# A change to a kernel

A Trainium2 kernel in Tile. Each change is traced through the code before it is run; then its result is given, and at the end why.

## The inputs

From the reference program:

~~~python
D_MODEL = 2048
BATCH = 1
SEQ = 256
DEPTH = 1
N_META = 16
POOL_WIDTH = 1024
POOL_GROUPS = 4
POOL_WINDOWS = (2, 4, 8, 16)
POOL_GC = POOL_WIDTH // POOL_GROUPS
CONV_WIDTH = 1024
CONV_K = 3
N_BRANCH = 2
IN_COLS = POOL_WIDTH + 3 * CONV_WIDTH + N_BRANCH * D_MODEL
PEER_HEADS = 8
PEER_QDIM = 256
PEER_HALF = PEER_QDIM // 2
N_KEYS = 128
N_EXPERTS = N_KEYS * N_KEYS
PEER_TOPK = 16
PEER_BLOCK = 128
DN_ALPHA = (2.0 * DEPTH) ** 0.25
DN_BETA = (8.0 * DEPTH) ** -0.25
LN_EPS = 1e-5
kernel_name = "hybrid_pool_shortconv_peer_deepnorm_block"
_drawn_inputs = setup_inputs
def setup_inputs(seed: int = 0) -> dict:
    key = jax.random.key(seed)
    ks = jax.random.split(key, 24)
    f32 = jnp.float32
    L = DEPTH
    def nrm(k, shape, scale):
        return jax.random.normal(k, shape, f32) * scale
    return {
        "x": nrm(ks[0], (BATCH, SEQ, D_MODEL), 1.0),
        "meta_tokens": nrm(ks[1], (N_META, D_MODEL), 1.0),
        "ln_in_g": 1.0 + nrm(ks[2], (D_MODEL,), 0.02),
        "ln_in_b": nrm(ks[3], (D_MODEL,), 0.02),
        "w_in": nrm(ks[4], (L, D_MODEL, IN_COLS), D_MODEL ** -0.5),
        "pool_w": nrm(ks[5], (L, POOL_GROUPS, POOL_GC, POOL_GC), POOL_GC ** -0.5),
        "pool_scale": 1.0 + nrm(ks[6], (L, POOL_WIDTH), 0.02),
        "pool_proj": nrm(ks[7], (L, POOL_WIDTH, D_MODEL), POOL_WIDTH ** -0.5),
        "conv_w": nrm(ks[8], (L, CONV_K, 1, CONV_WIDTH), CONV_K ** -0.5),
        "conv_b": nrm(ks[9], (L, CONV_WIDTH), 0.02),
        "conv_proj": nrm(ks[10], (L, CONV_WIDTH, D_MODEL), CONV_WIDTH ** -0.5),
        "w_out": nrm(ks[11], (L, D_MODEL, D_MODEL), DN_BETA * D_MODEL ** -0.5),
        "ln1_g": 1.0 + nrm(ks[12], (L, D_MODEL), 0.02),
        "ln1_b": nrm(ks[13], (L, D_MODEL), 0.02),
        "peer_wq": nrm(ks[14], (L, D_MODEL, PEER_HEADS * PEER_QDIM), D_MODEL ** -0.5),
        "peer_keys_1": nrm(ks[15], (L, PEER_HEADS, N_KEYS, PEER_HALF), PEER_HALF ** -0.5),
        "peer_keys_2": nrm(ks[16], (L, PEER_HEADS, N_KEYS, PEER_HALF), PEER_HALF ** -0.5),
        "expert_u": nrm(ks[17], (L, N_EXPERTS, D_MODEL), D_MODEL ** -0.5),
        "expert_v": nrm(ks[18], (L, N_EXPERTS, D_MODEL), DN_BETA * PEER_HEADS ** -0.5),
        "ln2_g": 1.0 + nrm(ks[19], (L, D_MODEL), 0.02),
        "ln2_b": nrm(ks[20], (L, D_MODEL), 0.02),
    }
def setup_inputs(seed=0):
    import zlib
    import numpy as np
    out = dict(_drawn_inputs(seed))
    spreads = {}
    factors = {'meta_tokens': 3.034,
     'pool_scale': 6.683,
     'conv_b': 6.623,
     'ln2_g': 8.5,
     'ln2_b': 8.361,
     'ln_in_b': 3.259}
    for name, (base, spread) in spreads.items():
        noise = np.random.default_rng([zlib.crc32(name.encode()), seed]).standard_normal(out[name].shape)
        drawn = base * np.exp(spread * noise) if base else spread * noise
        out[name] = __import__('jax').numpy.asarray(drawn.astype(out[name].dtype))
    for name, factor in factors.items():
        out[name] = (out[name] * factor).astype(out[name].dtype)
    return out
~~~

## The kernel

This version passes the check below. Lines that stand in the diff are not repeated here, as marked.

~~~python
from contextlib import ExitStack
import concourse.bass as bass
import concourse.tile as tile
from concourse import mybir
from concourse._compat import with_exitstack
from concourse.masks import make_identity
F32 = mybir.dt.float32
F32R = mybir.dt.float32r
I32 = mybir.dt.int32
U32 = mybir.dt.uint32
AF = mybir.ActivationFunctionType
OP = mybir.AluOpType
AX = mybir.AxisListType
PSUM = bass.MemoryType.PSUM
P = 128
D = 2048
KD = D // P
T = 256
NT = T // P
META = 16
TT = T + META
WINDOWS = (2, 4, 8, 16)
NCH = 8
HEADS = 8
TOPK = 16
NKEY = 128
NCT = 2 * HEADS
ALPHA = 2.0 ** 0.25
EPS = 1e-5
LOWEST = -3.4e38
SEG = [(0, 16), (1, 8), (2, 5), (3, 4), (4, 3), (5, 2), (6, 2), (7, 2)]
# ... lines 32 to 51 stand in the diff
        nc.scalar.copy(hi, full)
        lo_part(lo, full, hi)
    def load(src, shape=None):
# ... lines 55 to 61 stand in the diff
            nc.scalar.copy(hi, raw[:, s])
            lo_part(lo, raw[:, s], hi, lo_eng)
            yield hi, lo
    def mm3(ps, whi, wlo, xhi, xlo, first, last):
# ... lines 66 to 71 stand in the diff
    ident = const.tile([P, P], F32, name="ident")
# ... lines 73 to 80 stand in the diff
        nc.gpsimd.tensor_tensor(r[:n], r[:n], neghalf[:n], op=OP.pow)
        return r
    def stats(st, src, c, n):
        nc.vector.bn_stats(out=st[:n, c, :], in_=src)
    def st_tile():
        return const.tile([P, 4, 6], F32, name="st", bufs=4)
    def mean_rstd(st, n):
        mv = const.tile([P, 2], F32, name="mv", bufs=4)
        nc.vector.bn_aggr(out=mv[:n], in_=st[:n])
# ... lines 90 to 99 stand in the diff
            for c in range(2):
                nc.sync.dma_start(res[:, t, c * 1024:(c + 1) * 1024],
                                  x[t * P:(t + 1) * P, c * 1024:(c + 1) * 1024])
        nc.sync.dma_start(sm, small)
        scale_c = sm[:, 0:8]
        conv_w = sm[:, 8:32].rearrange("p (k c) -> p k c", k=3)
        conv_b = sm[:, 32:40]
        g_in = sm[:, 40:56]
        b_in = sm[:, 56:72]
        make_identity(nc, ident)
        nc.gpsimd.iota(iota, pattern=[[1, P]], base=0, channel_multiplier=0,
                       allow_small_or_imprecise_dtypes=True)
        nc.gpsimd.memset(neghalf, -0.5)
        for src, n, in ((mt[:META], META), (res[:, 0], P), (res[:, 1], P)):
            st = st_tile()
            for c in range(4):
                stats(st, src[:, c * 512:(c + 1) * 512], c, n)
            mv, r = mean_rstd(st, n)
            normalize(nc.vector, src, src, mv, r, n)
        h_hi = pers.tile([P, KD, TT], F32R, name="h_hi")
        h_lo = pers.tile([P, KD, TT], F32R, name="h_lo")
        for k in range(KD):
            ps = ps_mm()
            ks = slice(k * P, (k + 1) * P)
            nc.tensor.transpose(ps[:, 0:META], mt[:META, ks], ident[:META, :META])
            for t in range(NT):
                nc.tensor.transpose(ps[:, META + t * P:META + (t + 1) * P], res[:, t, ks], ident)
            ht = a2.tile([P, TT], F32, name="ht", bufs=2)
            nc.scalar.activation(ht, ps[:, :TT], AF.Identity, bias=b_in[:, k:k + 1], scale=g_in[:, k:k + 1])
            nc.vector.tensor_copy(h_hi[:, k], ht)
            lo_part(h_lo[:, k], ht, h_hi[:, k])
        lg = lnp.tile([P, D], F32, name="lng")
        lb = lnp.tile([P, D], F32, name="lnb")
        wi = [0]
        def in_tile(cols0):
            ps = ps_mm()
# ... lines 136 to 142 stand in the diff
                    mm3(ps[:, :n], hi[:, cs], lo[:, cs], h_hi[:, k, cols0:], h_lo[:, k, cols0:],
                        k == 0, k == KD - 1)
            return ps[:, :n]
        ya_hi = a1.tile([P, NCH, T], F32R, name="ya_hi")
        ya_lo = a1.tile([P, NCH, T], F32R, name="ya_lo")
        yb_hi = a1.tile([P, NCH, T], F32R, name="yb_hi")
        yb_lo = a1.tile([P, NCH, T], F32R, name="yb_lo")
        pooled = {}
        for g, w in enumerate(WINDOWS):
            a = a2.tile([P, 2, TT], F32, name="a")
            for j in range(2):
                nc.scalar.copy(a[:, j], in_tile(0))
            prev, width = a, 1
            while width < w:
                cur = a2.tile([P, 2, TT], F32, name="win", bufs=2)
                lo_t = 2 * width - 1
                nc.vector.tensor_tensor(cur[:, :, lo_t:], prev[:, :, lo_t:],
                                        prev[:, :, lo_t - width:TT - width], op=OP.add)
                prev, width = cur, 2 * width
            po = a2.tile([P, 2, T], F32, name="po", bufs=1)
            nc.vector.scalar_tensor_tensor(po, prev[:, :, META:], 1.0 / w, a[:, :, META:],
                                           op0=OP.mult, op1=OP.subtract)
            p_hi = a2.tile([P, 2, T], F32R, name="p_hi", bufs=2)
            p_lo = a2.tile([P, 2, T], F32R, name="p_lo", bufs=2)
            split(p_hi, p_lo, po)
            pooled[g] = (p_hi, p_lo)
            if g == 0:
                praw = load(pool_w, lambda t: t.rearrange("p a b -> p (a b)"))
                bcast_row(lg, lin_g)
                bcast_row(lb, lin_b)
                for t in range(NT):
                    nc.gpsimd.tensor_tensor(res[:, t], res[:, t], lg, op=OP.mult)
# ... lines 175 to 181 stand in the diff
                        ps = ps_mm()
                        for ck in range(2):
                            o = (gg % 2) * 512 + ck * 256 + dt * P
                            mm3(ps[:, :T], hi[:, o:o + P], lo[:, o:o + P],
                                pooled[gg][0][:, ck], pooled[gg][1][:, ck], ck == 0, ck == 1)
                        n = gg * 2 + dt
                        y = a2.tile([P, T], F32, name="y")
                        nc.vector.tensor_scalar(y, ps[:, :T], scale_c[:, n:n + 1], None, op0=OP.mult)
                        split(ya_hi[:, n], ya_lo[:, n], y)
        for c in range(NCH):
            zh = a2.tile([P, TT], F32, name="zh", bufs=1)
            nc.scalar.copy(zh, in_tile(0))
            z = a2.tile([P, TT], F32, name="z", bufs=1)
            nc.vector.tensor_tensor(z, in_tile(0), zh, op=OP.mult)
            cv = a2.tile([P, T], F32, name="cv", bufs=1)
            nc.vector.tensor_scalar(cv, z[:, META - 2:TT - 2], conv_w[:, 0, c:c + 1], conv_b[:, c:c + 1],
                                    op0=OP.mult, op1=OP.add)
            for k in (1, 2):
                nc.vector.scalar_tensor_tensor(cv, z[:, META - 2 + k:TT - 2 + k], conv_w[:, k, c:c + 1], cv,
# ... lines 201 to 208 stand in the diff
            nc.scalar.activation(g0, in_tile(META), AF.Sigmoid)
# ... lines 210 to 216 stand in the diff
                    mm3(ps[:, :T], hi[:, cs], lo[:, cs], xh[:, k], xl[:, k], k == 0, k == NCH - 1)
                pss.append(ps)
            nc.vector.tensor_tensor(g0, pss[0][:, :T], g0, op=OP.mult)
            nc.vector.tensor_tensor(g1, pss[1][:, :T], g1, op=OP.mult)
            nc.vector.tensor_tensor(g0, g0, g1, op=OP.add)
# ... lines 222 to 350 stand in the diff
            ps = ps_mm()
            for i in range(3):
                nc.tensor.transpose(ps[:, i * P:(i + 1) * P], ijf[:, i], ident)
# ... lines 354 to 395 stand in the diff
                    mm3(ps[:, :T], hi[:, cs], lo[:, cs], x_hi[:, k, :T], x_lo[:, k, :T], k == 0, k == KD - 1)
            gl = gelp.tile([P, T], F32, name="gl")
# ... lines 398 to 417 stand in the diff
                    for t in range(NT):
                        ts = slice(t * P, (t + 1) * P)
                        for st_, mv_, lab in ((c_hi, hi, 0), (c_hi, lo, 1), (c_lo, hi, 2)):
                            for c in range(2):
                                cs = slice(c * 512, (c + 1) * 512)
                                nc.tensor.matmul(pss[t][c], st_[:, ts], mv_[:, cs],
                                                 start=first and lab == 0, stop=last and lab == 2)
            for t in range(NT):
# ... lines 426 to 453 stand in the diff
        bcast_row(lb2, ln2_b)
        for t in range(NT):
            st = st_tile()
            for c in range(4):
                stats(st, res[:, t, c * 512:(c + 1) * 512], c, P)
# ... lines 459 to 469 stand in the diff
    from concourse.bass_utils import run_bass_kernel_spmd as run
    def c(a):
        return np.ascontiguousarray(a)
    i = {k: np.asarray(v) for k, v in inputs.items()}
    w = i["w_in"][0].reshape(KD, P, 64, P).transpose(2, 1, 0, 3)
    order = list(range(8))
    for n in range(8):
        order += [8 + n, 24 + n, 16 + n]
    for n in range(16):
        order += [32 + n, 48 + n]
    w = c(w[order]).reshape(64, P, D)
    small = c(np.concatenate([
        i["pool_scale"][0].reshape(8, P).T,
        i["conv_w"][0, :, 0].reshape(3 * 8, P).T,
        i["conv_b"][0].reshape(8, P).T,
        i["ln_in_g"].reshape(KD, P).T,
        i["ln_in_b"].reshape(KD, P).T,
    ], axis=1))
    pool_w = c(i["pool_w"][0].reshape(4, 2, P, 256).transpose(2, 0, 1, 3)).reshape(P, D)
    def by_m(a):
        return a.reshape(8, P, KD, P).transpose(2, 1, 0, 3)
    projs = c(np.stack([by_m(i["pool_proj"][0]), by_m(i["conv_proj"][0])], axis=2)).reshape(KD, P, D)
# ... lines 492 to 498 stand in the diff
        "projs": projs, "w_out": by_chunk(i["w_out"][0]), "wq": by_chunk(i["peer_wq"][0]), "keys": keys,
        "eu": eu, "ev": c(i["expert_v"][0]),
        "ln1_g": c(i["ln1_g"][0]), "ln1_b": c(i["ln1_b"][0]),
        "ln2_g": c(i["ln2_g"][0]), "ln2_b": c(i["ln2_b"][0]),
        "lin_g": c(i["ln_in_g"]), "lin_b": c(i["ln_in_b"]),
    }
    nc = bacc.Bacc("TRN2", target_bir_lowering=False, num_devices=1, dynamic_dma_scratch_size=1024)
    args = {n: nc.dram_tensor(f"in_{n}", a.shape, mybir.dt.from_np(a.dtype), kind="ExternalInput").ap()
            for n, a in arrays.items()}
    out = nc.dram_tensor("out_y", (T, D), F32, kind="ExternalOutput").ap()
    with tile.TileContext(nc) as tc:
        block(tc, out=out, **args)
    r = run(nc, [{f"in_{n}": a for n, a in arrays.items()}], core_ids=[0])
    return r.results[0]["out_y"].reshape(1, T, D)
~~~

## The check

Each version is built for the chip and then run in the instruction-level simulator with its race detector on. The run must end, and the outputs must be finite and agree with the reference within bounds. A version can fail by a data race, a semaphore race, a deadlock, NaN or inf, wrong values, a read of memory that it has not written, or a refusal by the build. The simulator fills memory that was never written with NaN and refuses most reads of bytes that still belong to an earlier tile. Tile gives a tile its slot at its first write; tiles of one tag take their slots in the order in which the code first writes them, while other ready work may be reordered; a deadlock over slots is found when the kernel is built.

## Change 1, to the kernel above

~~~diff
--- before.py
+++ after.py
@@ -32,20 +32,23 @@
 NCAND = 50
 NB = 4
 NBLK = NKEY // NB
-LEAD = 4
-HALF_I = NKEY // 2
+LEAD = 18
+PIECES = (16, 48, 16, 48)
 @with_exitstack
 def block(ctx, tc, x, meta, w_in, small, pool_w, projs, w_out, wq, keys, eu, ev,
           ln1_g, ln1_b, ln2_g, ln2_b, lin_g, lin_b, out):
     nc = tc.nc
-    const = ctx.enter_context(tc.tile_pool(name="const", bufs=1))
-    pers = ctx.enter_context(tc.tile_pool(name="pers", bufs=1))
-    raws = ctx.enter_context(tc.tile_pool(name="raws", bufs=3))
-    parts = ctx.enter_context(tc.tile_pool(name="parts", bufs=3))
+    def pool(stack, name, bufs, side="left"):
+        return stack.enter_context(tc.tile_pool(name=name, bufs=bufs, side=side, reuse_waits="tile"))
+    const = pool(ctx, "const", 1)
+    pers = pool(ctx, "pers", 1)
+    raws = pool(ctx, "raws", 3)
     mm = ctx.enter_context(tc.tile_pool(name="mm", bufs=4, space=PSUM))
     accp = ctx.enter_context(tc.tile_pool(name="accp", bufs=1, space=PSUM))
     def ps_mm():
         return mm.tile([P, 512], F32, name="mm")
+    def ps_acc(t, c):
+        return accp.tile([P, 512], F32, name=f"acc{t}{c}")
     def lo_part(lo, full, hi, eng=None):
         (eng or nc.vector).tensor_tensor(lo, full, hi.bitcast(F32), op=OP.subtract)
     def split(hi, lo, full):
@@ -55,7 +58,7 @@
         t = raws.tile([P, 2, 1024], F32, name="raw")
         nc.sync.dma_start(t if shape is None else shape(t), src)
         return t
-    def halves(raw, lo_eng=None):
+    def halves(parts, raw, lo_eng=None):
         for s in range(2):
             hi = parts.tile([P, 1024], F32R, name="whi")
             lo = parts.tile([P, 1024], F32R, name="wlo")
@@ -66,6 +69,10 @@
         nc.tensor.matmul(ps, whi, xhi, start=first, stop=False)
         nc.tensor.matmul(ps, whi, xlo, start=False, stop=False)
         nc.tensor.matmul(ps, wlo, xhi, start=False, stop=last)
+    def mm3x(ps, xhi, xlo, whi, wlo, first, last):
+        nc.tensor.matmul(ps, xhi, whi, start=first, stop=False)
+        nc.tensor.matmul(ps, xhi, wlo, start=False, stop=False)
+        nc.tensor.matmul(ps, xlo, whi, start=False, stop=last)
     def bcast_row(t, src):
         nc.sync.dma_start(t, bass.AP(tensor=src.tensor, offset=src.offset, ap=[[0, P], [1, D]]))
     res = pers.tile([P, NT, D], F32, name="res")
@@ -73,8 +80,10 @@
     iota = const.tile([P, P], F32, name="iota")
     neghalf = const.tile([P, 1], F32, name="neghalf")
     sm = const.tile([P, 72], F32, name="sm")
-    keys_hi = const.tile([P, NCT, NKEY], F32R, name="keys_hi")
-    keys_lo = const.tile([P, NCT, NKEY], F32R, name="keys_lo")
+    i_T = const.tile([P, T], F32, name="i_T")
+    j_T = const.tile([P, T], F32, name="j_T")
+    g_hiT = const.tile([P, T], F32, name="g_hiT")
+    g_loT = const.tile([P, T], F32, name="g_loT")
     def rstd_of(mv, n):
         r = const.tile([P, 1], F32, name="rstd", bufs=4)
         nc.vector.tensor_scalar(r[:n], mv[:n, 1:2], EPS, None, op0=OP.add)
@@ -90,10 +99,14 @@
         return mv, rstd_of(mv, n)
     def normalize(eng, dst, src, mv, r, n):
         eng.tensor_scalar(dst, src, mv[:n, 0:1], r[:n], op0=OP.subtract, op1=OP.mult)
+    p_ln = ExitStack()
+    lnp = pool(p_ln, "lnp", 1, "right")
+    p_m = ExitStack()
+    mp = pool(p_m, "mp", 1, "right")
     with ExitStack() as pa:
-        lnp = pa.enter_context(tc.tile_pool(name="lnp", bufs=1))
-        a1 = pa.enter_context(tc.tile_pool(name="a1", bufs=1))
-        a2 = pa.enter_context(tc.tile_pool(name="a2", bufs=1))
+        parts = pool(pa, "parts", 3)
+        a1 = pool(pa, "a1", 1)
+        a2 = pool(pa, "a2", 1)
         mt = lnp.tile([P, D], F32, name="lng")
         nc.sync.dma_start(mt[:META], meta)
         for t in range(NT):
@@ -136,7 +149,7 @@
             n = TT - cols0
             raw = load(w_in[wi[0]], lambda t: t.rearrange("p a b -> p (a b)"))
             wi[0] += 1
-            for s, (hi, lo) in enumerate(halves(raw)):
+            for s, (hi, lo) in enumerate(halves(parts, raw)):
                 for kk in range(8):
                     k = s * 8 + kk
                     cs = slice(kk * P, (kk + 1) * P)
@@ -175,7 +188,7 @@
                     nc.gpsimd.tensor_tensor(res[:, t], res[:, t], lb, op=OP.add)
             if g % 2 == 1:
                 if g == 1:
-                    pw = halves(praw)
+                    pw = halves(parts, praw)
                 hi, lo = next(pw)
                 for gg in (g - 1, g):
                     for dt in range(2):
@@ -201,8 +214,8 @@
                                                op0=OP.mult, op1=OP.add)
             nc.vector.tensor_tensor(cv, in_tile(META), cv, op=OP.mult)
             split(yb_hi[:, c], yb_lo[:, c], cv)
-        m_hi = a1.tile([P, KD, T], F32R, name="m_hi")
-        m_lo = a1.tile([P, KD, T], F32R, name="m_lo")
+        m_hi = mp.tile([P, KD, T], F32R, name="m_hi")
+        m_lo = mp.tile([P, KD, T], F32R, name="m_lo")
         for m in range(KD):
             praw = load(projs[m], lambda t: t.rearrange("p a b -> p (a b)"))
             g0 = a2.tile([P, T], F32, name="g0", bufs=2)
@@ -210,7 +223,7 @@
             g1 = a2.tile([P, T], F32, name="g1", bufs=2)
             nc.scalar.activation(g1, in_tile(META), AF.Sigmoid)
             pss = []
-            for (hi, lo), (xh, xl) in zip(halves(praw), ((ya_hi, ya_lo), (yb_hi, yb_lo))):
+            for (hi, lo), (xh, xl) in zip(halves(parts, praw), ((ya_hi, ya_lo), (yb_hi, yb_lo))):
                 ps = ps_mm()
                 for k in range(NCH):
                     cs = slice(k * P, (k + 1) * P)
@@ -222,129 +235,141 @@
             split(m_hi[:, m], m_lo[:, m], g0)
         bcast_row(lg, ln1_g)
         bcast_row(lb, ln1_b)
-        def row_major(weights, c, t, xh, xl, ps):
+    with ExitStack() as pw:
+        parts = pool(pw, "parts", 8 + 2)
+        def two_tiles(weights, xh, xl, lo_engs, done):
+            kept, ps = [], {}
+            def use(t, n):
+                c, s = divmod(n, 8)
+                if s == 0:
+                    ps[t] = ps_acc(t, c % 2)
+                hi, lo = kept[n]
+                ts = slice(t * P, (t + 1) * P)
+                for kk in range(2):
+                    k = s * 2 + kk
+                    cs = slice(kk * 512, (kk + 1) * 512)
+                    mm3x(ps[t], xh[:, k, ts], xl[:, k, ts], hi[:, cs], lo[:, cs], k == 0, k == KD - 1)
+                if s == 7:
+                    done(t, c, ps[t])
+            for n in range(32 + 8):
+                if n < 32:
+                    if n % 2 == 0:
+                        raw = load(weights[n // 8, n % 8 // 2], lambda v: v.rearrange("p a b -> p (a b)"))
+                        gen = halves(parts, raw, lo_engs(n))
+                    kept.append(next(gen))
+                    use(0, n)
+                if n >= 8:
+                    use(1, n - 8)
+        st1 = [st_tile(), st_tile()]
+        x_hi = pers.tile([P, KD, TT], F32R, name="h_hi")
+        x_lo = pers.tile([P, KD, TT], F32R, name="h_lo")
+        def out_done(t, c, ps):
+            cs = slice(c * 512, (c + 1) * 512)
+            nc.vector.scalar_tensor_tensor(res[:, t, cs], res[:, t, cs], ALPHA, ps, op0=OP.mult, op1=OP.add)
+            stats(st1[t], res[:, t, cs], c, P)
+            if c < 3:
+                return
+            mv, r = mean_rstd(st1[t], P)
+            ts = slice(t * P, (t + 1) * P)
             for q in range(4):
-                raw = load(weights[c, q], lambda v: v.rearrange("p a b -> p (a b)"))
-                for s, (hi, lo) in enumerate(halves(raw)):
-                    for kk in range(2):
-                        k = q * 4 + s * 2 + kk
-                        cs = slice(kk * 512, (kk + 1) * 512)
-                        ts = slice(t * P, (t + 1) * P)
-                        mm3x(ps, xh[:, k, ts], xl[:, k, ts], hi[:, cs], lo[:, cs], k == 0, k == KD - 1)
-        def mm3x(ps, xh, xl, hi, lo, first, last):
-            nc.tensor.matmul(ps, xh, hi, start=first, stop=False)
-            nc.tensor.matmul(ps, xh, lo, start=False, stop=False)
-            nc.tensor.matmul(ps, xl, hi, start=False, stop=last)
-        for t in range(NT):
-            st = st_tile()
-            for c in range(4):
-                ps = ps_mm()
-                row_major(w_out, c, t, m_hi, m_lo, ps)
-                cs = slice(c * 512, (c + 1) * 512)
-                nc.vector.scalar_tensor_tensor(res[:, t, cs], res[:, t, cs], ALPHA, ps, op0=OP.mult, op1=OP.add)
-                stats(st, res[:, t, cs], c, P)
-            mv, r = mean_rstd(st, P)
-            normalize(nc.vector, res[:, t], res[:, t], mv, r, P)
-            nc.vector.tensor_tensor(res[:, t], res[:, t], lg, op=OP.mult)
-            nc.vector.tensor_tensor(res[:, t], res[:, t], lb, op=OP.add)
-    x_hi = pers.tile([P, KD, TT], F32R, name="h_hi")
-    x_lo = pers.tile([P, KD, TT], F32R, name="h_lo")
-    pb = ctx.enter_context(tc.tile_pool(name="pb", bufs=1))
-    gelp = ctx.enter_context(tc.tile_pool(name="gelp", bufs=NB * LEAD + 2))
-    coefp = ctx.enter_context(tc.tile_pool(name="coefp", bufs=NB + 1))
-    ohp = ctx.enter_context(tc.tile_pool(name="ohp", bufs=2))
-    i_T = pb.tile([P, T], F32, name="i_T")
-    j_T = pb.tile([P, T], F32, name="j_T")
-    g_hiT = pb.tile([P, T], F32R, name="g_hiT")
-    g_loT = pb.tile([P, T], F32, name="g_loT")
-    with ExitStack() as pt:
-        tk = pt.enter_context(tc.tile_pool(name="tk", bufs=1))
-        tk2 = pt.enter_context(tc.tile_pool(name="tk2", bufs=2))
-        kraw = [load(keys[s], lambda v: v.rearrange("p a b -> p (a b)")[:, :1024]) for s in range(2)]
-        for s in range(2):
-            kh = keys_hi.rearrange("p a b -> p (a b)")[:, s * 1024:(s + 1) * 1024]
-            kl = keys_lo.rearrange("p a b -> p (a b)")[:, s * 1024:(s + 1) * 1024]
-            split(kh, kl, kraw[s][:, 0])
-        def to_xT(t):
-            for q in range(4):
+                cs = slice(q * 512, (q + 1) * 512)
+                nc.vector.scalar_tensor_tensor(res[:, t, cs], res[:, t, cs], mv[:, 0:1], lg[:, cs],
+                                               op0=OP.subtract, op1=OP.mult)
+                nc.vector.scalar_tensor_tensor(res[:, t, cs], res[:, t, cs], r, lb[:, cs],
+                                               op0=OP.mult, op1=OP.add)
                 ps = ps_mm()
                 for kk in range(4):
                     k = q * 4 + kk
                     nc.tensor.transpose(ps[:, kk * P:(kk + 1) * P], res[:, t, k * P:(k + 1) * P], ident)
                 p4 = ps.rearrange("p (a b) -> p a b", a=4)
-                ts = slice(t * P, (t + 1) * P)
                 split(x_hi[:, q * 4:q * 4 + 4, ts], x_lo[:, q * 4:q * 4 + 4, ts], p4)
-            nc.scalar.mul(res[:, t], res[:, t], ALPHA)
-        def scores(t):
-            s_sb = tk2.tile([P, NCT, NKEY], F32, name="s_sb")
-            for c in range(4):
-                ps = ps_mm()
-                row_major(wq, c, t, x_hi, x_lo, ps)
-                qs = tk2.tile([P, 512], F32, name="qs", bufs=1)
-                nc.scalar.copy(qs, ps)
-                pq = ps_mm()
-                for i in range(4):
-                    nc.tensor.transpose(pq[:, i * P:(i + 1) * P], qs[:, i * P:(i + 1) * P], ident)
-                q_hi = tk2.tile([P, 512], F32R, name="q_hi")
-                q_lo = tk2.tile([P, 512], F32R, name="q_lo")
-                split(q_hi, q_lo, pq)
-                pss = ps_mm()
-                for i in range(4):
-                    ct = c * 4 + i
-                    qc = slice(i * P, (i + 1) * P)
-                    mm3x(pss[:, qc], q_hi[:, qc], q_lo[:, qc], keys_hi[:, ct], keys_lo[:, ct], True, True)
-                nc.scalar.copy(s_sb[:, c * 4:(c + 1) * 4, :], pss.rearrange("p (a b) -> p a b", a=4))
-            return s_sb
+                nc.gpsimd.tensor_scalar(res[:, t, cs], res[:, t, cs], ALPHA, None, op0=OP.mult)
+        two_tiles(w_out, m_hi, m_lo, lambda n: nc.gpsimd if n % 4 == 1 else nc.vector, out_done)
+        p_m.close()
+        rt = pool(pw, "rt", 1, "right")
+        rt2 = pool(pw, "rt2", 2, "right")
         def top16(src, v, vi):
             nc.vector.max(out=v[:, 0:8], in_=src)
             nc.vector.max_index(out=vi[:, 0:8], in_max=v[:, 0:8], in_values=src)
             nc.vector.match_replace(out=src, in_to_replace=v[:, 0:8], in_values=src, imm_value=LOWEST)
             nc.vector.max(out=v[:, 8:16], in_=src)
             nc.vector.max_index(out=vi[:, 8:16], in_max=v[:, 8:16], in_values=src)
-        def route(t, s_sb):
-            v = tk.tile([P, NCT, TOPK], F32, name="v")
-            vi = tk.tile([P, NCT, TOPK], U32, name="vi")
-            for ct in range(NCT):
-                top16(s_sb[:, ct], v[:, ct], vi[:, ct])
-            vf = tk.tile([P, NCT, TOPK], F32, name="vf")
+        chunk_keys = {}
+        efs = [rt.tile([P, HEADS, TOPK], F32, name=f"ef{t}") for t in range(NT)]
+        tops = [rt.tile([P, HEADS, TOPK], F32, name=f"top{t}") for t in range(NT)]
+        def get_keys(c):
+            if c not in chunk_keys:
+                kr = rt.tile([P, 4, NKEY], F32, name="kr")
+                nc.sync.dma_start(kr, keys[:, c])
+                kh = rt2.tile([P, 4, NKEY], F32R, name="kh")
+                kl = rt2.tile([P, 4, NKEY], F32R, name="kl")
+                split(kh, kl, kr)
+                chunk_keys[c] = (kh, kl)
+            return chunk_keys[c]
+        def q_done(t, c, ps):
+            kh, kl = get_keys(c)
+            qs = rt.tile([P, 512], F32, name="qs")
+            nc.scalar.copy(qs, ps)
+            pq = ps_mm()
+            for i in range(4):
+                nc.tensor.transpose(pq[:, i * P:(i + 1) * P], qs[:, i * P:(i + 1) * P], ident)
+            q_hi = rt2.tile([P, 512], F32R, name="q_hi")
+            q_lo = rt2.tile([P, 512], F32R, name="q_lo")
+            split(q_hi, q_lo, pq)
+            pss = ps_mm()
+            for i in range(4):
+                qc = slice(i * P, (i + 1) * P)
+                mm3x(pss[:, qc], q_hi[:, qc], q_lo[:, qc], kh[:, i], kl[:, i], True, True)
+            s_sb = rt2.tile([P, 4, NKEY], F32, name="s_sb")
+            nc.scalar.copy(s_sb, pss.rearrange("p (a b) -> p a b", a=4))
+            v = rt2.tile([P, 4, TOPK], F32, name="v")
+            vi = rt2.tile([P, 4, TOPK], U32, name="vi")
+            for i in range(4):
+                top16(s_sb[:, i], v[:, i], vi[:, i])
+            vf = rt2.tile([P, 4, TOPK], F32, name="vf")
             nc.vector.tensor_copy(vf, vi)
             vv = v.rearrange("p (h s) k -> p s h k", s=2)
             ff = vf.rearrange("p (h s) k -> p s h k", s=2)
             nc.vector.tensor_scalar(ff[:, 0], ff[:, 0], float(NKEY), None, op0=OP.mult)
-            cs = tk.tile([P, HEADS, NCAND], F32, name="cs")
-            ci = tk.tile([P, HEADS, NCAND], F32, name="ci")
-            for dst, s in ((cs, vv), (ci, ff)):
+            cs = rt2.tile([P, 2, NCAND], F32, name="cs")
+            ci = rt2.tile([P, 2, NCAND], F32, name="ci")
+            for dst, s, eng in ((cs, vv, nc.vector), (ci, ff, nc.gpsimd)):
                 o = 0
                 for a, n in SEG:
-                    nc.vector.tensor_tensor(dst[:, :, o:o + n], s[:, 0, :, a:a + 1].to_broadcast([P, HEADS, n]),
-                                            s[:, 1, :, 0:n], op=OP.add)
+                    eng.tensor_tensor(dst[:, :, o:o + n], s[:, 0, :, a:a + 1].to_broadcast([P, 2, n]),
+                                      s[:, 1, :, 0:n], op=OP.add)
                     o += n
-                nc.vector.tensor_tensor(dst[:, :, o:o + 8], s[:, 0, :, 8:16],
-                                        s[:, 1, :, 0:1].to_broadcast([P, HEADS, 8]), op=OP.add)
-            top = tk.tile([P, HEADS, TOPK], F32, name="top")
-            pos = tk.tile([P, HEADS, TOPK], U32, name="pos")
-            for h in range(HEADS):
+                eng.tensor_tensor(dst[:, :, o:o + 8], s[:, 0, :, 8:16],
+                                  s[:, 1, :, 0:1].to_broadcast([P, 2, 8]), op=OP.add)
+            hs = slice(2 * c, 2 * c + 2)
+            top = tops[t][:, hs]
+            pos = rt2.tile([P, 2, TOPK], U32, name="pos")
+            for h in range(2):
                 top16(cs[:, h], top[:, h], pos[:, h])
-            posf = tk.tile([P, HEADS, TOPK], F32, name="posf")
+            posf = rt2.tile([P, 2, TOPK], F32, name="posf")
             nc.vector.tensor_copy(posf, pos)
-            shape = [P, HEADS, TOPK, NCAND]
-            eq = tk.tile(shape, F32, name="eq")
+            shape = [P, 2, TOPK, NCAND]
+            eq = rt.tile(shape, F32, name="eq")
             nc.vector.tensor_tensor(eq, iota[:, None, None, :NCAND].to_broadcast(shape),
                                     posf[:, :, :, None].to_broadcast(shape), op=OP.is_equal)
             nc.vector.tensor_tensor(eq, eq, ci[:, :, None, :].to_broadcast(shape), op=OP.mult)
-            ef = tk.tile([P, HEADS * TOPK], F32, name="ef")
-            nc.vector.tensor_reduce(out=ef, in_=eq.rearrange("p h k c -> p (h k) c"), axis=AX.X, op=OP.add)
-            ei = tk.tile([P, HEADS * TOPK], I32, name="ei")
-            nc.vector.tensor_copy(ei, ef)
-            ij = tk.tile([P, 2, HEADS * TOPK], I32, name="ij")
+            nc.vector.tensor_reduce(out=efs[t][:, hs].rearrange("p h k -> p (h k)"),
+                                    in_=eq.rearrange("p h k c -> p (h k) c"), axis=AX.X, op=OP.add)
+            if c == 3:
+                finish(t)
+        def finish(t):
+            top = tops[t]
+            ei = rt.tile([P, HEADS * TOPK], I32, name="ei")
+            nc.vector.tensor_copy(ei, efs[t].rearrange("p h k -> p (h k)"))
+            ij = rt.tile([P, 2, HEADS * TOPK], I32, name="ij")
             nc.vector.tensor_scalar(ij[:, 0], ei, 7, None, op0=OP.arith_shift_right)
             nc.vector.tensor_scalar(ij[:, 1], ei, NKEY - 1, None, op0=OP.bitwise_and)
-            ijf = tk.tile([P, 3, HEADS * TOPK], F32, name="ijf")
+            ijf = rt.tile([P, 3, HEADS * TOPK], F32, name="ijf")
             nc.vector.tensor_copy(ijf[:, 0:2], ij)
             gt = ijf[:, 2].rearrange("p (h k) -> p h k", h=HEADS)
             nc.vector.tensor_tensor(gt, top, top[:, :, 0:1].to_broadcast([P, HEADS, TOPK]), op=OP.subtract)
             nc.scalar.activation(gt, gt, AF.Exp)
-            sums = tk.tile([P, HEADS, 1], F32, name="sums")
+            sums = rt.tile([P, HEADS, 1], F32, name="sums")
             nc.vector.tensor_reduce(out=sums, in_=gt, axis=AX.X, op=OP.add)
             nc.vector.reciprocal(sums, sums)
             nc.vector.tensor_tensor(gt, gt, sums.to_broadcast([P, HEADS, TOPK]), op=OP.mult)
@@ -354,42 +379,43 @@
             ts = slice(t * P, (t + 1) * P)
             nc.scalar.copy(i_T[:, ts], ps[:, 0:P])
             nc.scalar.copy(j_T[:, ts], ps[:, P:2 * P])
-            nc.scalar.copy(g_hiT[:, ts], ps[:, 2 * P:3 * P])
-            lo_part(g_loT[:, ts], ps[:, 2 * P:3 * P], g_hiT[:, ts])
-        to_xT(0)
-        s0 = scores(0)
-        to_xT(1)
-        route(0, s0)
-        s1 = scores(1)
-        route(1, s1)
-    with ExitStack() as pgs:
-        pg = pgs.enter_context(tc.tile_pool(name="pg", bufs=1))
-        def gates(hf, G):
-            for tg in range(T // 8):
+            nc.scalar.copy(g_hiT[:, ts].bitcast(F32R), ps[:, 2 * P:3 * P])
+            nc.vector.tensor_tensor(g_loT[:, ts], ps[:, 2 * P:3 * P], g_hiT[:, ts], op=OP.subtract)
+        two_tiles(wq, x_hi, x_lo, lambda n: nc.gpsimd, q_done)
+    p_ln.close()
+    with ExitStack() as pb:
+        parts = pool(pb, "parts", 3)
+        gelp = pool(pb, "gelp", LEAD + 2)
+        ohp = pool(pb, "ohp", 2)
+        coefp = pool(pb, "coefp", NB + 1)
+        pg = pool(pb, "pg", 1)
+        GT = 8
+        rmax = max(PIECES)
+        def gates(i0, rows, G):
+            for t0 in range(0, T, GT):
+                A = ohp.tile([P, GT, rmax], F32, name="A")
+                Ah = ohp.tile([P, GT, rmax], F32R, name="Ah")
+                Al = ohp.tile([P, GT, rmax], F32R, name="Al")
+                shape = [P, GT, rows]
+                nc.vector.tensor_tensor(A[:, :, :rows], iota[:, None, i0:i0 + rows].to_broadcast(shape),
+                                        i_T[:, t0:t0 + GT, None].to_broadcast(shape), op=OP.is_equal)
+                for dst, g in ((Ah, g_hiT), (Al, g_loT)):
+                    nc.vector.tensor_tensor(dst[:, :, :rows], A[:, :, :rows],
+                                            g[:, t0:t0 + GT, None].to_broadcast(shape), op=OP.mult)
                 ps = ps_mm()
-                for s in range(2):
-                    t0 = tg * 8 + s * 4
-                    A = ohp.tile([P, 4, HALF_I], F32R, name="A")
-                    Bh = ohp.tile([P, 4, P], F32R, name="Bh")
-                    Bl = ohp.tile([P, 4, P], F32R, name="Bl")
-                    shape = [P, 4, HALF_I]
-                    nc.vector.tensor_tensor(A, iota[:, None, hf * HALF_I:(hf + 1) * HALF_I].to_broadcast(shape),
-                                            i_T[:, t0:t0 + 4, None].to_broadcast(shape), op=OP.is_equal)
-                    for u in range(4):
-                        tt = t0 + u
-                        for B, gT in ((Bh, g_hiT.bitcast(F32)), (Bl, g_loT)):
-                            nc.vector.tensor_scalar(B[:, u], iota, j_T[:, tt:tt + 1], gT[:, tt:tt + 1],
-                                                    op0=OP.is_equal, op1=OP.mult)
-                        o = ps[:, (s * 4 + u) * HALF_I:(s * 4 + u + 1) * HALF_I]
-                        nc.tensor.matmul(o, Bh[:, u], A[:, u], start=True, stop=False)
-                        nc.tensor.matmul(o, Bl[:, u], A[:, u], start=False, stop=True)
-                nc.scalar.copy(G[:, :, tg * 8:(tg + 1) * 8],
-                               ps.rearrange("p (t i) -> p i t", t=8))
+                for u in range(GT):
+                    if u % 4 == 0:
+                        B = ohp.tile([P, 4, P], F32R, name="B")
+                    nc.vector.tensor_scalar(B[:, u % 4], iota, j_T[:, t0 + u:t0 + u + 1], None, op0=OP.is_equal)
+                    o = ps[:, u * rows:(u + 1) * rows]
+                    nc.tensor.matmul(o, B[:, u % 4], Ah[:, u, :rows], start=True, stop=False)
+                    nc.tensor.matmul(o, B[:, u % 4], Al[:, u, :rows], start=False, stop=True)
+                nc.scalar.copy(G[:, :, t0:t0 + GT], ps[:, :GT * rows].rearrange("p (t i) -> p i t", t=GT))
         gels = {}
         def up(e, lo_eng):
             raw = load(eu[e], lambda t: t.rearrange("p a b -> p (a b)"))
             ps = ps_mm()
-            for s, (hi, lo) in enumerate(halves(raw, lo_eng)):
+            for s, (hi, lo) in enumerate(halves(parts, raw, lo_eng)):
                 for kk in range(8):
                     k = s * 8 + kk
                     cs = slice(kk * P, (kk + 1) * P)
@@ -398,20 +424,21 @@
             nc.scalar.activation(gl, ps[:, :T], AF.Gelu)
             gels[e] = gl
         coefs = {}
-        def coef(e, G):
+        def coef(e):
             gl = gels.pop(e)
-            nc.vector.tensor_tensor(gl, gl, G[:, e % HALF_I, :], op=OP.mult)
+            G, r, _ = G_of[e]
+            nc.vector.tensor_tensor(gl, gl, G[:, r, :], op=OP.mult)
             c_hi = coefp.tile([P, T], F32R, name="c_hi")
             c_lo = coefp.tile([P, T], F32R, name="c_lo")
             split(c_hi, c_lo, gl)
             coefs[e] = (c_hi, c_lo)
         def down(b, dh):
             es = range(b * NB, (b + 1) * NB)
-            pss = [[accp.tile([P, 512], F32, name=f"acc{t}{c}") for c in range(2)] for t in range(NT)]
+            pss = [[ps_acc(t, c) for c in range(2)] for t in range(NT)]
             for e0 in range(b * NB, (b + 1) * NB, 2):
                 src = ev[e0 * P:(e0 + 2) * P, dh * 1024:(dh + 1) * 1024].rearrange("(e p) d -> p e d", p=P)
                 raw = load(src)
-                for s, (hi, lo) in enumerate(halves(raw)):
+                for s, (hi, lo) in enumerate(halves(parts, raw)):
                     e = e0 + s
                     c_hi, c_lo = coefs[e]
                     first, last = e == es[0], e == es[-1]
@@ -426,28 +453,31 @@
                 for c in range(2):
                     cs = slice(dh * 1024 + c * 512, dh * 1024 + (c + 1) * 512)
                     nc.vector.tensor_tensor(res[:, t, cs], res[:, t, cs], pss[t][c], op=OP.add)
-        Gs = {}
-        n_up = 0
-        for b in range(LEAD):
+        G_of = {}
+        def piece(n):
+            if n < len(PIECES):
+                i0, rows = sum(PIECES[:n]), PIECES[n]
+                G = pg.tile([P, rows, T], F32, name=f"G{n % 2}")
+                gates(i0, rows, G)
+                for r in range(rows):
+                    G_of[i0 + r] = (G, r, n if r == 0 else None)
+        for e in range(LEAD):
+            up(e, nc.gpsimd)
+        piece(0)
+        n_up = LEAD
+        for b in range(NBLK):
             for e in range(b * NB, (b + 1) * NB):
-                up(e, nc.gpsimd)
-        Gs[0] = pg.tile([P, HALF_I, T], F32, name="G")
-        gates(0, Gs[0])
-        for b in range(NBLK):
-            if b * NB == HALF_I:
-                Gs[1] = pg.tile([P, HALF_I, T], F32, name="G")
-                gates(1, Gs[1])
-            for e in range(b * NB, (b + 1) * NB):
-                coef(e, Gs[e // HALF_I])
-            ups = [e for e in range((b + LEAD) * NB, (b + LEAD + 1) * NB) if e < NKEY]
-            for e in ups[:NB // 2]:
-                up(e, None)
-            down(b, 0)
-            for e in ups[NB // 2:]:
-                up(e, None)
-            down(b, 1)
+                if G_of[e][2] is not None:
+                    piece(G_of[e][2] + 1)
+                coef(e)
+            for dh in range(2):
+                for _ in range(NB // 2):
+                    if n_up < NKEY:
+                        up(n_up, None)
+                        n_up += 1
+                down(b, dh)
     with ExitStack() as pf:
-        lnq = pf.enter_context(tc.tile_pool(name="lnq", bufs=1))
+        lnq = pool(pf, "lnq", 1)
         lg2 = lnq.tile([P, D], F32, name="lg2")
         lb2 = lnq.tile([P, D], F32, name="lb2")
         bcast_row(lg2, ln2_g)
@@ -459,11 +489,15 @@
             mv, r = mean_rstd(st, P)
             for c in range(4):
                 cs = slice(c * 512, (c + 1) * 512)
-                eng = nc.gpsimd if c == 3 else nc.vector
-                normalize(eng, res[:, t, cs], res[:, t, cs], mv, r, P)
-                eng.tensor_tensor(res[:, t, cs], res[:, t, cs], lg2[:, cs], op=OP.mult)
-                eng.tensor_tensor(res[:, t, cs], res[:, t, cs], lb2[:, cs], op=OP.add)
-                nc.sync.dma_start(out[t * P:(t + 1) * P, cs], res[:, t, cs])
+                o = res[:, t, cs]
+                if c == 3:
+                    normalize(nc.gpsimd, o, o, mv, r, P)
+                    nc.gpsimd.tensor_tensor(o, o, lg2[:, cs], op=OP.mult)
+                    nc.gpsimd.tensor_tensor(o, o, lb2[:, cs], op=OP.add)
+                else:
+                    nc.vector.scalar_tensor_tensor(o, o, mv[:, 0:1], lg2[:, cs], op0=OP.subtract, op1=OP.mult)
+                    nc.vector.scalar_tensor_tensor(o, o, r, lb2[:, cs], op0=OP.mult, op1=OP.add)
+                nc.sync.dma_start(out[t * P:(t + 1) * P, cs], o)
 def kernel(**inputs):
     import numpy as np
     import concourse.bacc as bacc
@@ -492,7 +526,7 @@
     def by_chunk(a):
         return c(a.reshape(4, 4, P, 4, 512).transpose(3, 0, 2, 1, 4)).reshape(4, 4, P, D)
     keys = np.stack([i["peer_keys_1"][0], i["peer_keys_2"][0]], axis=1)
-    keys = c(keys.reshape(2, 8, NKEY, P).transpose(0, 3, 1, 2)).reshape(2, P, 1024)
+    keys = c(keys.reshape(4, 4, NKEY, P).transpose(3, 0, 1, 2))
     eu = c(i["expert_u"][0].reshape(NKEY, P, KD, P).transpose(0, 3, 2, 1)).reshape(NKEY, P, D)
     arrays = {
         "x": c(i["x"][0]), "meta": c(i["meta_tokens"]), "w_in": w, "small": small, "pool_w": pool_w,
~~~

### Trace

1. The hunks, in order.
- Constants: `LEAD` 4→18, now counted in experts; `PIECES = (16, 48, 16, 48)` replaces `HALF_I`.
- Pools: helper with `side` and `reuse_waits`; `ps_acc` names `acc{t}{c}`; `halves` takes its pool; `mm3x` moves up.
- `const`: `keys_hi/lo` leave; `i_T, j_T, g_hiT, g_loT` enter, `g_hiT` now F32.
- `lnp` and `mp` go to the right side, with `m_hi/m_lo` in `mp`.
- `row_major` becomes `two_tiles`, ten parts slots per tag; `out_done` does norm 1 and the transposes; `q_done` routes two heads per chunk; `finish` ends a token tile.
- `gates` multiplies g into the `A` side and works in pieces with tags `G0`, `G1`.
- `down` uses `ps_acc`; the main loop uses `piece` and `n_up`.
- The final norm is fused; the host layout of `keys` is new.

2. Space, bytes per partition. `res` 16384, `h_hi`+`h_lo` 34816, `raws` 24576: 75776. `const` holds 4096 for the four T-wide tiles and roughly 2000 more, so about 81900.
- Phase a: parts 24576, a1 32768, a2 about 27300, lnp 16384, mp 32768: about 215700.
- Phase w, first half: parts 81920, lnp 16384, mp 32768: about 213000. Second half: rt about 15700 and rt2 about 24200 replace mp: about 220100.
- Phase b: parts 24576, gelp 20480, ohp 2×(1536·3+2048)=13312, coefp 10240, pg 16384+49152=65536: about 216000.
The old phase b was 75776+16384+4096+18432+10240+10240+65536+24576, plus about 2000: about 227300, and it built. Every new total is at least 7000 under that.

3. Do the pools nest? Right side: lnp, mp; `p_m.close()` removes mp, the top; then rt, rt2 open and close with `pw`; then `p_ln.close()`. Left side: the pa pools close before `pw`'s parts open. Each side is last-in first-out. The name `pw` is first a generator, both of whose items are taken at g=1 and g=3, then an ExitStack; no later code uses the generator.

4. `two_tiles`, slots. At n=0, `kept[0]` is written and `use(0,0)` runs. At n=8: tile 8 written, `use(0,8)`, `use(1,0)`. At n=10 the tile needs slot 0; its last reader `use(1,0)` came at n=8. At n=31, slot 1 held tile 21, last read at n=29. n=32..39 drain `use(1,24..31)`. The second call's tile 0 follows all of those in code. Could order of first writes close a cycle? No tile waits on a reader placed after it.

5. `two_tiles`, indices. Even n loads `weights[n // 8, n % 8 // 2]`; k = 2s+kk with s=n%8. For n=13: c=1, quarter 2, second half, k=10 and 11; the old formula gives 2·4+2+0=10. `lo_engs(n)` is called only for even n, so `n % 4 == 1` never holds and all of w_out's low parts go to the vector engine. That affects speed alone.

6. PSUM. `mm` has four banks, `accp` four tags of one bank: eight. Accumulation for t=0 and t=1 interleaves but in different banks, so one group's `first_mm` cannot clear the other's bits, given the bank-sized zero region the Trainium skill's PSUM page states. Chunk c=2 reuses `acc00` at n=16; `done(0,0)` read it at n=7.

7. `out_done`. ((x−mean)·g)·r+b equals the old expression. `lg`, `lb` hold ln1 rows, loaded at the end of phase a. `r` is passed whole as the per-partition scalar: a [P,1] tile. The transposes read `res` before the gpsimd ALPHA multiply; same bytes, so the write-after-read is tracked. `x_hi` takes `h_hi`'s slot at first write at (0,3), after every `in_tile` read. Columns 256..271 stay unwritten, but readers use `ts` or `:T`. `st1` tiles are the fourth and fifth of tag `st`, four slots: the fifth waits on the first, long consumed.

8. Keys. Stacked (8,2,128,128), reshaped (4,4,NKEY,P), transposed to [P,4,4,NKEY]: index c·4+i = 2h+s, as before. `keys[:, c]` matches `kr`. Done order: (0,0),(0,1),(1,0),(0,2),(1,1),(0,3),(1,2),(1,3). `kh` for c=2 is first written at (0,2), after (1,0) used c=0; c=3 at (0,3), after (1,1). Two slots suffice.

9. Routing. `v` [P,4,16] rearranges to s=2, h=2. SEG covers 16+8+5+4+3+2+2+2=42, plus 8 = 50 = NCAND, so `cs` and `ci` are fully written. `ci` is added on gpsimd from SBUF operands only, legal for that engine. `tops[t][:, hs]` and `efs[t][:, hs]` fill heads 2c and 2c+1; `finish` at c=3 comes after all four chunks of that t. The eight heads are written before being read.

10. `finish`. `g_hiT[:, ts].bitcast(F32R)` is written by ScalarE and then read as F32 in the subtraction: same 4-byte elements. Some lines between normalisation and transposes are left out; the diff leaves them alone.

11. `gates`. Widest piece: 8×48=384 fp32 in a 512 bank. Tags A, Ah, Al are written to `:rows` and read to `:rows`, so the unwritten tail at rows=16 is not read. `B` is renewed at u=0 and u=4. Product: B[slot,j]ᵀ·(A·g)[slot,i] gives [j,i], matching G[:, r, t]. The old form put g on B; the algebra is equal, and hi is already rounded. Each group has its start and stop matmuls adjacent, so a following start in the bank harms no open sum.

12. Pieces: starts 0, 16, 64, 80, ending 128. At e=0 piece(1) fills G1; at e=16 piece(2) rewrites G0, whose readers e=0..15 were issued; at e=64 piece(3) rewrites G1 after e=63; at e=80 `piece(4)` does nothing. `G_of[16]` exists from e=0. The G0 tag holds 16 rows both times, G1 48.

13. Ups. 18 gels before b=0, 20 slots. Block 0 consumes 0..3, then up(18..21); up(20) takes slot 0, freed by coef(0). At b=27 n_up goes 126→128 and stops. Block b needs e≤4b+3, and at least 4b+18 ups (capped at 128) precede it. `coefp` has five slots for four; older readers are in the previous `down`.

14. Final norm: c<3 fused with the same algebra, c=3 on gpsimd as before; the DMA follows the last write of `o`.

15. Weighing. No step leaves a fault open. The riskiest new accesses are the reuse of kept weight slots, closed by `use(1, n - 8)` preceding tile n+2, and G0's rewrite at e=16, closed by `coef` having consumed e<16. What remains is builder acceptance of the pool options and of narrow F32R operands. The forecast is a pass.

Verdict before the run: it passes the check (chance of passing: 85 in 100).

### Result

The version passed the check.

## Why change 1 passed

A near version was refused by the build:

~~~text
ValueError: Not enough space for pool "rt2" with 27.625 kb per partition, max_allocated=0 in MemoryType.SB. There was 25.625 kb per partition left
  Pool allocated at kernel.py:42
  line 544, in kernel: block(tc, out=out, **args)
~~~

From that version to this one:

~~~diff
--- before.py
+++ after.py
@@ -237,5 +237,5 @@
         bcast_row(lb, ln1_b)
     with ExitStack() as pw:
-        parts = pool(pw, "parts", 8 + 3)
+        parts = pool(pw, "parts", 8 + 2)
         def two_tiles(weights, xh, xl, lo_engs, done):
             kept, ps = [], {}
@@ -300,5 +300,5 @@
         def get_keys(c):
             if c not in chunk_keys:
-                kr = rt2.tile([P, 4, NKEY], F32, name="kr")
+                kr = rt.tile([P, 4, NKEY], F32, name="kr")
                 nc.sync.dma_start(kr, keys[:, c])
                 kh = rt2.tile([P, 4, NKEY], F32R, name="kh")
~~~

The tightest place is SBUF when `rt2 = pool(pw, "rt2", 2, "right")` opens beside `parts`. Each slot of `parts` costs 8192 bytes over `whi` and `wlo`. `rt2` holds five 2048-byte tiles, three of 256, two of 400 (416 when padded to 32 bytes) and two of 128: 12096 bytes, or 23.625 KiB at two buffers.

In the near version `kr` also sat in `rt2`, adding 4 KiB: exactly the 27.625 in the message, against 25.625 left. `parts = pool(pw, "parts", 8 + 2)` frees 8 KiB. `kr = rt.tile(...)` takes 4 KiB from `rt2` and adds 2 KiB to `rt`. Now 31.625 KiB is left for 23.625, a margin of 8 KiB. By the same sums the first edit alone would leave 33.625 for 27.625, and the second alone 23.625 for 23.625; neither was run.

Ten slots still suffice: `use(1, n - 8)` finishes with tile n−8 before tile n+2 needs its slot. The single `kr` is consumed by `split(kh, kl, kr)` before the next chunk's load. The deciding rule, that a pool must fit what the open pools leave, comes from the message.

The trace in hindsight. The forecast was right. Step 2 decided it: its 220100 bytes for the second half of phase w agrees with the message's sizes, and step 4 shows that ten slots are enough. One false step: step 10 says "Some lines between normalisation and transposes are left out". None are: the hunk ends at old line 350, and `ps = ps_mm()` with the transpose loop is printed directly after it. Nothing rested on that remark. The pass settles for the checker the doubts left in step 15, the pool options and the narrow F32R operands; it settles nothing about the chip.

To carry over. When a change adds pools or raises `bufs`, sum every pool open at the same moment, multiplying each tag by its buffers. Also check that the reduced slot count still outlasts the farthest delayed reader.
